# A change to a kernel

A Trainium2 kernel in raw Bass for eight cores. Each change is traced through the code before it is run; then its result is given, and at the end why.

## The inputs

From the reference program:

~~~python
D_MODEL = 1024
BATCH = 8
SEQ = 2048
DEPTH = 4
GRID_W = 64
CTX_LEN = 256
N_MIXERS = 3
Q_BLOCK = 128
ROPE_THETA = 10000.0
LN_EPS = 1e-5
RMS_EPS = 1e-6
NEG_INF = -1e30
A_HEADS = 8
A_KV_HEADS = 2
A_HEAD_DIM = 128
B_HEADS = 16
B_KV_HEADS = 4
B_HEAD_DIM = 64
WINDOW = 128
C_HEADS = 8
C_HEAD_DIM = 64
N_GROUPS = 4
EXPERTS_PER_GROUP = 8
EXPERT_FF = 512
TOP_K = 2
N_A = (DEPTH + 2) // 3
N_B = (DEPTH + 1) // 3
N_C = DEPTH // 3
DEEPNORM_ALPHA = (2.0 * DEPTH) ** 0.25
DEEPNORM_BETA = (8.0 * DEPTH) ** -0.25
kernel_name = 'hybrid_diffusion_backbone'
def setup_inputs(seed: int = 0) -> dict:
    key = jax.random.key(seed)
    ks = iter(jax.random.split(key, 32))
    D = D_MODEL
    def nrm(shape, scale):
        return jax.random.normal(next(ks), shape, jnp.float32) * scale
    a_qkv = (A_HEADS + 2 * A_KV_HEADS) * A_HEAD_DIM
    b_qkv = (B_HEADS + 2 * B_KV_HEADS) * B_HEAD_DIM
    c_qkv = 3 * 2 * C_HEADS * C_HEAD_DIM
    n_exp = N_GROUPS * EXPERTS_PER_GROUP
    return {
        'x': nrm((BATCH, SEQ, D), 1.0),
        'c': nrm((BATCH, D), 1.0),
        'ctx': nrm((BATCH, CTX_LEN, D), 1.0),
        'c_ctx': nrm((D,), 1.0),
        'w_mod': nrm((DEPTH, D, 6 * D), 0.5 * D ** -0.5),
        'b_mod': nrm((DEPTH, 6 * D), 0.02),
        'ln_gain': 1.0 + nrm((DEPTH, 2, D), 0.02),
        'ln_bias': nrm((DEPTH, 2, D), 0.02),
        'a_w_qkv': nrm((N_A, D, a_qkv), D ** -0.5),
        'a_q_gain': 1.0 + nrm((N_A, A_HEAD_DIM), 0.02),
        'a_k_gain': 1.0 + nrm((N_A, A_HEAD_DIM), 0.02),
        'a_w_o': nrm((N_A, A_HEADS * A_HEAD_DIM, D), DEEPNORM_BETA * (A_HEADS * A_HEAD_DIM) ** -0.5),
        'b_w_qkv': nrm((N_B, D, b_qkv), D ** -0.5),
        'b_sink': nrm((N_B, B_HEADS), 0.5),
        'b_w_o': nrm((N_B, B_HEADS * B_HEAD_DIM, D), DEEPNORM_BETA * (B_HEADS * B_HEAD_DIM) ** -0.5),
        'c_w_qkv': nrm((N_C, D, c_qkv), D ** -0.5),
        'c_lam_q1': nrm((N_C, C_HEAD_DIM), 0.1),
        'c_lam_k1': nrm((N_C, C_HEAD_DIM), 0.1),
        'c_lam_q2': nrm((N_C, C_HEAD_DIM), 0.1),
        'c_lam_k2': nrm((N_C, C_HEAD_DIM), 0.1),
        'c_subln_gain': 1.0 + nrm((N_C, 2 * C_HEAD_DIM), 0.02),
        'c_w_o': nrm((N_C, 2 * C_HEADS * C_HEAD_DIM, D), DEEPNORM_BETA * (2 * C_HEADS * C_HEAD_DIM) ** -0.5),
        'moe_w_group': nrm((DEPTH, D, N_GROUPS), D ** -0.5),
        'moe_b_group': nrm((DEPTH, N_GROUPS), 0.01),
        'moe_w_expert': nrm((DEPTH, D, n_exp), D ** -0.5),
        'moe_b_expert': nrm((DEPTH, n_exp), 0.01),
        'moe_w_gate': nrm((DEPTH, N_GROUPS, EXPERTS_PER_GROUP, D, EXPERT_FF), D ** -0.5),
        'moe_w_up': nrm((DEPTH, N_GROUPS, EXPERTS_PER_GROUP, D, EXPERT_FF), D ** -0.5),
        'moe_w_down': nrm((DEPTH, N_GROUPS, EXPERTS_PER_GROUP, EXPERT_FF, D), DEEPNORM_BETA * EXPERT_FF ** -0.5),
    }
~~~

## The kernel

This version passes the check below. Parts that the changes do not touch are left out, as marked.

~~~python
import contextlib
import itertools
import math
import numpy as np
import concourse.bass as bass
import concourse.mybir as mybir
from concourse.bass_utils import run_bass_kernel_spmd
F32 = mybir.dt.float32
BF16 = mybir.dt.bfloat16
I32 = mybir.dt.int32
AF = mybir.ActivationFunctionType
ALU = mybir.AluOpType
AX = mybir.AxisListType
D = 1024
SEQ = 2048
NCTX = 256
NT = SEQ + NCTX
NTILE = NT // 128
DEPTH = 4
ALPHA = (2.0 * DEPTH) ** 0.25
LN_EPS = 1e-5
RMS_EPS = 1e-6
# ... lines 23 to 35 stand in the diff
        self.ring = ring
        self.reg = None
        self.eng = eng
        self.fn = fn
        self.deps = deps
        self.dma = dma
# ... lines 42 to 45 left out
        self.bg = False
class Prog:
    ENGS = ("pe", "act", "dve", "pool", "sp")
# ... lines 49 to 57 left out
    def add(self, eng, fn, r=(), w=(), dma=False, bg=False, ring=None):
# ... lines 59 to 72 left out
        ring = ring or eng
        op = _Op(eng, fn, deps, dma, idx, ring)
        op.bg = bg
# ... lines 76 to 97 left out
    def pe(self, fn, r=(), w=()):
        return self.add("pe", fn, r, w)
    def act(self, fn, r=(), w=()):
        return self.add("act", fn, r, w)
    def dve(self, fn, r=(), w=()):
        return self.add("dve", fn, r, w)
    def pool(self, fn, r=(), w=()):
        return self.add("pool", fn, r, w)
    def dma(self, eng, fn, r=(), w=(), bg=False, ring=None):
        return self.add(eng, fn, r, w, dma=True, bg=bg, ring=ring)
    def emit(self):
# ... lines 109 to 124 left out
        for op in ops:
            if op.dma:
# ... lines 127 to 129 left out
                op.dsem = (op.ring, n % rl)
# ... lines 131 to 139 left out
        with contextlib.ExitStack() as es:
            csem = {e: es.enter_context(nc.semaphore("s_" + e)) for e in self.ENGS}
            dsem = {}
            for e in dcount:
                for k in range(min(ring_len(e), dcount[e])):
                    dsem[(e, k)] = es.enter_context(nc.semaphore("d_%s_%d" % (e, k)))
# ... lines 146 to 212 left out
            def _(eng):
                run("pe", eng)
            @block.scalar
            def _(eng):
                run("act", eng)
            @block.vector
            def _(eng):
                run("dve", eng)
            @block.gpsimd
            def _(eng):
                run("pool", eng)
            @block.sync
            def _(eng):
                run("sp", eng)
def _consts():
# ... lines 228 to 238 left out
    def tab(hd):
        nf = hd // 4
        t = np.arange(SEQ)
        row = (t // 64).astype(np.float32)
# ... lines 243 to 272 left out
INPUT_SHAPES = {
# ... lines 274 to 284 left out
def build_nc(n_layers=DEPTH):
    nc = bass.Bass("TRN2", target_bir_lowering=False)
    I = {k: nc.dram_tensor(k, v, F32, kind="ExternalInput").ap() for k, v in INPUT_SHAPES.items()}
    out = nc.dram_tensor("out", [SEQ, D], F32, kind="ExternalOutput").ap()
    xs = nc.dram_tensor("xs_scr", [NT, D], F32, kind="Internal").ap()
    md = nc.dram_tensor("md_scr", [4, 2, 6 * D], F32, kind="Internal").ap()
    hd_ = nc.dram_tensor("h_scr", [NT, D], BF16, kind="Internal").ap()
    ys = nc.dram_tensor("y_scr", [MAXB * 128, D], F32, kind="Internal").ap()
    wc = [nc.dram_tensor("wc_scr%d" % k, [32, 128, WSLOT], BF16, kind="Internal").ap() for k in range(n_layers)]
    base = [16512]
    def alloc(name, shape, dt, off=None):
        nbytes = int(np.prod(shape[1:])) * (2 if dt == BF16 else 4)
        if off is None:
            off = base[0]
            base[0] += (nbytes + 63) // 64 * 64
        return nc.alloc_sbuf_tensor_at(name, shape, dt, offset=off)
# ... lines 301 to 307 left out
    modT = alloc("modT", [128, 8, 8], F32)
    small = alloc("small", [128, 64], F32)
    esb = alloc("esb", [128, 16], F32)
    lnp = alloc("lnp", [128, 2, D], F32)
    gb = alloc("gb", [128, 2, D], F32)
    wr = alloc("wr", [128, 8, 36], F32)
    brb = alloc("brb", [128, 36], F32)
# ... lines 315 to 319 left out
    btab = alloc("btab", [1, 68, 4], I32)
    rscr = alloc("rscr", [128, 64], F32)
    onesF = alloc("onesF", [1, 128], F32)
    W0 = base[0]
    KB = 1024
# ... lines 325 to 329 left out
    lamv = alloc("lamv", [128, 4, 64], F32, W0 + 66 * KB)
    zt = alloc("zt", [128, D], F32, W0 + 67 * KB)
    wv = alloc("wv", [128, 8, 512], BF16, W0 + 58 * KB)
    hT = alloc("hT", [128, 8, NT], BF16, W0 + 72 * KB)
    qT = alloc("qT", [128, 8, NT], BF16, W0 + 108 * KB)
    wbuf = alloc("wbuf", [128, NSLOT * WSLOT], BF16, W0)
# ... lines 336 to 340 left out
    M0 = W0 + 144 * KB
    wring = [alloc("wring%d" % i, [128, 8, 128], BF16, M0 + 2 * KB * i) for i in range(4)]
    w_o = alloc("w_o", [128, 8, D], BF16, M0)
    hF = [alloc("hF%d" % i, [128, D], F32, W0 + 72 * KB + 4 * KB * i) for i in range(2)]
    hB = [alloc("hB%d" % i, [128, 8, 128], BF16, W0 + 80 * KB + 2 * KB * i) for i in range(2)]
    Lall = alloc("Lall", [128, NTILE, 36], F32, M0 + 28 * KB)
    xg = [alloc("xg%d" % i, [128, D], BF16, M0 + 2 * KB * i) for i in range(4)]
    xT = [alloc("xT%d" % i, [128, 8, 128], BF16, M0 + 8 * KB + 2 * KB * i) for i in range(2)]
    sil = [alloc("sil%d" % i, [128, 512], F32, M0 + 12 * KB + 2 * KB * i) for i in range(2)]
    hid = [alloc("hid%d" % i, [128, 4, 128], BF16, M0 + 16 * KB + KB * i) for i in range(2)]
    hidT = [alloc("hidT%d" % i, [128, 4, 128], BF16, M0 + 18 * KB + KB * i) for i in range(2)]
    yo = [alloc("yo%d" % i, [128, D], F32, M0 + 20 * KB + 4 * KB * i) for i in range(2)]
    rA = [alloc("rA%d" % i, [128, NTILE, 32], F32, M0 + 2304 * i) for i in range(6)]
    rB = [alloc("rB%d" % i, [128, NTILE], F32, M0 + 6 * 2304 + 128 * i) for i in range(16)]
    rC = [alloc("rC%d" % i, [128, 32, NTILE], F32, M0 + 16 * KB + 2304 * i) for i in range(2)]
    rI = [alloc("rI%d" % i, [128, 2, NTILE], I32, M0 + 21 * KB + 256 * i) for i in range(4)]
    rE = [alloc("rE%d" % i, [128, 32], F32, M0 + 22 * KB + 128 * i) for i in range(8)]
    bM = alloc("bM", [128, NTILE, 32], BF16, M0 + 23 * KB)
    rG = alloc("rG", [128, 5, NTILE, 4], F32, M0 + 24 * KB + 512)
    assert NSLOT * WSLOT * 2 <= 120 * KB
    ohr = alloc("ohr", [128, 2 * NTILE, 128], BF16, W0 + 120 * KB)
    ohq = alloc("ohq", [128, 2 * NTILE, MAXB], BF16, W0 + 120 * KB + 9216)
    ohx = alloc("ohx", [128, 2 * NTILE, 2, MAXB], BF16, W0 + 120 * KB + 9216 + 4864)
    S = [alloc("S%d" % i, [128, 512], F32, M0 + 18 * KB + 2 * KB * i) for i in range(4)]
# ... lines 365 to 371 stand in the diff
    m_sb = alloc("m_sb", [2, 6 * D], F32, W0 + 32 * KB)
    bm = alloc("bm", [2, 6 * D], F32, W0 + 56 * KB)
    psall = nc.alloc_psum_tensor("psall", [128, 4096], F32)
    ps = [psall[:, i * 512:(i + 1) * 512] for i in range(8)]
    PS = ["ps%d" % i for i in range(8)]
    P = Prog(nc)
    P.dma("sp", lambda e: e.dma_start(out=identF[:], in_=I["k_ident"]), w=["identF"])
    P.dma("pool", lambda e: e.dma_start(out=rt128[:], in_=I["k_rt128"]), w=["rt128"])
    P.dma("pool", lambda e: e.dma_start(out=rt64[:], in_=I["k_rt64"]), w=["rt64"])
    P.dve(lambda e: e.memset(ones_bf[:], 1.0), w=["ones_bf"])
    P.dve(lambda e: e.memset(onesF[:], 1.0), w=["onesF"])
    P.dma("sp", lambda e: e.dma_start(out=aux[:], in_=I["k_aux"]), w=["aux"])
    P.dma("pool", lambda e: e.dma_start(out=ltri[:], in_=I["k_aux"][:, 128:256]), w=["ltri"])
    P.dma("pool", lambda e: e.dma_start(out=identB[:], in_=I["k_ident"]), w=["identB"])
    P.dma("sp", lambda e: e.dma_start(out=cT[:, :, 0], in_=I["c"].rearrange("(c p) -> p c", p=128)), w=["cT"])
    P.dma("sp", lambda e: e.dma_start(out=cT[:, :, 1], in_=I["c_ctx"].rearrange("(c p) -> p c", p=128)), w=["cT"])
    P.act(lambda e: e.activation(out=sT[:], in_=cT[:], func=AF.Silu), r=["cT"], w=["sT"])
    cnt = 0
    for i in range(n_layers):
        for r_ in range(2):
            P.dma("sp", lambda e, i=i, r_=r_: e.dma_start(out=bm[r_:r_ + 1, :], in_=I["b_mod"][i:i + 1, :]), w=["bm"])
        for j in range(12):
            s = cnt % 2
            cnt += 1
            P.dma("sp", lambda e, i=i, j=j, s=s: e.dma_start(
                out=wm[s][:], in_=I["w_mod"][i][:, j * 512:(j + 1) * 512].rearrange("(c p) n -> p c n", p=128)),
# ... lines 398 to 402 left out
                     r=["sT", "wm%d" % s], w=[PS[j % 2]])
            P.dve(lambda e, j=j, pb=pb: e.tensor_tensor(out=m_sb[0:2, j * 512:(j + 1) * 512], in0=pb[0:2, :],
                                                        in1=bm[0:2, j * 512:(j + 1) * 512], op=ALU.add),
# ... lines 406 to 418 stand in the diff
                out=modT[:, slot, :], in_=md[i][row, v * D:(v + 1) * D].rearrange("(c p) -> p c", p=128)),
                r=["md%d" % i], w=["modT%d" % slot])
        for slot in (1, 3):
            P.dve(lambda e, slot=slot: e.tensor_scalar(out=modT[:, slot, :], in0=modT[:, slot, :], scalar1=1.0,
# ... lines 423 to 432 stand in the diff
        for h in range(2):
            P.dve(lambda e, h=h: e.bn_stats(out=st6[:, h, :], in_=src[:, h * 512:(h + 1) * 512]), r=[nm_src], w=["st6" + z])
        P.dve(lambda e: e.bn_aggr(out=rscr[:, o + 12:o + 14], in_=rscr[:, o:o + 12]), r=["st6" + z], w=["mv" + z])
        P.act(lambda e: e.activation(out=rscr[:, o + 14:o + 15], in_=rscr[:, o + 13:o + 14], func=AF.Ln, bias=small[:, 0:1], scale=1.0),
              r=["mv" + z, "small"], w=["sd" + z])
        P.act(lambda e: e.activation(out=rscr[:, o + 15:o + 16], in_=rscr[:, o + 14:o + 15], func=AF.Exp, scale=-0.5), r=["sd" + z], w=["rstd" + z])
    def ln_apply(t, src, dst, nm_src, nm_dst):
        o, z = 32 * (t % 2), "_%d" % (t % 2)
        P.dve(lambda e: e.tensor_scalar(out=rscr[:, o + 16:o + 17], in0=rscr[:, o + 12:o + 13], scalar1=rscr[:, o + 15:o + 16], scalar2=-1.0,
# ... lines 442 to 449 stand in the diff
            P.pe(lambda e, c=c, pb=pb: e.transpose(out=pb[:, (c % 4) * 128:(c % 4 + 1) * 128],
                                                   in_=src[:, c * 128:(c + 1) * 128], identity=identF[:]),
                 r=[nm_src, "identF"], w=[PS[pb2 + c // 4]])
        for c in range(8):
# ... lines 454 to 485 stand in the diff
        while cvq and cvq[0][0] <= i:
            conv_one()
    nblk = [0]
    def gather_tile(t):
        k = t % 4
        for q in range(2):
            P.dma("pool", lambda e, q=q: e.indirect_dma_start(
                out=yg[:, k, q, :], out_offset=None, in_=ys,
                in_offset=bass.IndirectOffsetOnAxis(ap=dest[:, q, t:t + 1], axis=0)),
                r=["dest"] + ["ys_%d" % b for b in range(nblk[0])], w=["yg%d_%d" % (k, q)])
    def load_x1(t):
        P.dma("sp", lambda e: e.dma_start(out=cx[t % 5][:], in_=xs[t * 128:(t + 1) * 128, :]), r=["xs_%d" % t], w=["cx%d" % (t % 5)])
    def combine_tile(t):
        k = t % 4
        row = 0 if t < 16 else 1
# ... lines 501 to 507 left out
        y0, y1 = yg[:, k, 0, :], yg[:, k, 1, :]
        n0, n1, xn = "yg%d_0" % k, "yg%d_1" % k, "cx%d" % (t % 5)
        P.dve(lambda e: e.tensor_scalar(out=y0, in0=y0, scalar1=wts[:, 0, t:t + 1], scalar2=None, op0=ALU.mult),
# ... lines 511 to 517 stand in the diff
    P.dve(lambda e: e.memset(small[:, 0:1], LN_EPS), w=["small"])
    P.dve(lambda e: e.memset(small[:, 1:2], RMS_EPS), w=["small"])
    def layer(i):
        kind, jj = i % 3, i // 3
# ... lines 522 to 554 stand in the diff
        for t in range(NTILE + lag):
            if t < NTILE:
                p1a_a(t)
            if 1 <= t < NTILE + 1:
                p1a_n(t - 1)
            if t >= lag:
# ... lines 561 to 582 stand in the diff
                  r=["small"], w=["small"])
            P.dma("sp", lambda e: e.dma_start(out=small[:, 7:8], in_=I["c_subln_gain"][0].rearrange("(p o) -> p o", o=1)), w=["small"])
            P.dve(lambda e: e.tensor_scalar(out=small[:, 7:8], in0=small[:, 7:8], scalar1=1.0 - lam_init, scalar2=None, op0=ALU.mult),
                  r=["small"], w=["small"])
        if i == 0:
            P.pool(lambda e: e.memset(zt[:], 0.0), w=["zt"])
            for b in range(32, MAXB):
                P.dma("sp", lambda e, b=b: e.dma_start(out=ys[b * 128:(b + 1) * 128, :], in_=zt[:]), r=["zt"], w=["ys_%d" % b])
# ... lines 591 to 596 left out
            bidx[0] = (bidx[0] + 1) % 6
            return Bs[bidx[0]], "B%d" % bidx[0]
        wcnt = [0]
        def load_wchunk(cols_list):
# ... lines 601 to 608 stand in the diff
        def proj_fm(wt, wnm, dstT, dst_c, dst_nm, mode):
            for (t0, n) in ST:
                if t0 >= SEQ and False:
                    continue
# ... lines 613 to 619 stand in the diff
                for kc in range(8):
                    P.pe(lambda e, kc=kc, pA=pA, t0=t0, n=n: e.matmul(pA[:, 0:n], lhsT=wt[:, kc, :], rhs=hT[:, kc, t0:t0 + n],
                                                                     start=(kc == 0), stop=(kc == 7)),
                         r=[wnm, wnm + "b"] + hT_names(t0, n), w=[nA])
                dst = dstT[:, dst_c, t0:t0 + n]
                dnm = "%s_%d_%d" % (dst_nm, dst_c, t0)
                if mode in ("A_q", "A_k"):
                    gcol = small[:, 2:3] if mode == "A_q" else small[:, 3:4]
# ... lines 628 to 632 left out
                    P.act(lambda e, qg=qg, pA=pA, n=n, gcol=gcol: e.activation(out=qg[:, 0:n], in_=pA[:, 0:n], func=AF.Identity, scale=gcol),
                          r=[nA, "small"], w=[qgn])
                    rs, rsn = nS()
                    P.act(lambda e, rs=rs, pB=pB, n=n: e.activation(out=rs[:, 0:n], in_=pB[:, 0:n], func=AF.Ln, scale=1.0 / 128,
                                                                   bias=small[:, 1:2]), r=[nB_, "small"], w=[rsn])
# ... lines 638 to 654 left out
                else:
# ... lines 656 to 668 left out
                    else:
                        P.act(lambda e, pA=pA, n=n, dst=dst: e.activation(out=dst, in_=pA[:, 0:n], func=AF.Identity), r=[nA], w=[dnm])
        def names_fm(nm, c, t0, n):
            res = []
            for (a, b) in ST:
                if a < t0 + n and t0 < a + b:
                    res.append("%s_%d_%d" % (nm, c, a))
            return res
        def plan(g):
            if kind == 0:
                ch = [([(0, (4 * g + j) * 128, 128)], qT, 4 * g + j, "qT", "A_q") for j in range(4)]
                ch.append(([(0, 1024 + g * 128, 128)], kT, 0, "kT", "A_k"))
            elif kind == 1:
# ... lines 682 to 684 left out
                ch = [([(0, (4 * g + j) * 128, 128)], qT, 4 * g + j, "qT", "rope") for j in range(4)]
                ch += [([(0, 1024 + (4 * g + j) * 128, 128)], kT, j, "kT", "rope") for j in range(4)]
            return ch
# ... lines 688 to 695 stand in the diff
            todo = [c[0] for c in chunks[3:]]
            if g == 0 and kind == 1:
                P.pool(lambda e: e.memset(Vb[:], 1.0), w=["Vb_%d" % t for t in range(NTILE)])
            load_wv(g)
            for ci, (cols, dstT, dc, dnm, mode) in enumerate(chunks):
                wt, wnm = ahead.pop(0)
                if todo:
                    ahead.append(load_wchunk(todo.pop(0)))
                proj_fm(wt, wnm, dstT, dc, dnm, mode)
            if g == 0:
# ... lines 706 to 716 stand in the diff
                          r=[pvn], w=["Vb_%d" % t])
                else:
# ... lines 719 to 725 stand in the diff
                conv_time(i, us)
                G = len(groups)
                pts = {}
                def qk(gi):
                    ents, c0, c1, ri = groups[gi]
                    b0 = 2 * (gi % 2)
                    bn = [PS[b0], PS[b0 + 1]]
                    for s_, ent in enumerate(ents):
                        lhs, rhs, names = qk_fn(ent)
                        P.pe(lambda e, s_=s_, lhs=lhs, rhs=rhs: e.matmul(ps[b0 + s_][:, c0:c1], lhsT=lhs, rhs=rhs[:, c0:c1], start=True, stop=True),
# ... lines 736 to 740 left out
                    src = psall[:, b0 * 512:(b0 + 2) * 512].rearrange("p (a b) -> p a b", a=2)
                    P.act(lambda e: e.activation(out=pt[:, :, c0:c1], in_=src[:, :, c0:c1], func=AF.Exp, scale=scale), r=bn, w=pn)
# ... lines 743 to 747 left out
                def pv(gi):
                    ents, c0, c1, ri = groups[gi]
# ... lines 750 to 771 left out
            if kind == 0:
                for j in range(4):
                    h = 4 * g + j
                    for (t0, n) in ST:
                        if t0 >= SEQ and not need_ctx:
                            continue
                        kcs = lat_kcs if t0 < SEQ else ctx_kcs
                        a = acnt[0] % 2
                        acnt[0] += 1
                        ob, zb = 4 + a, 6 + a
                        qn = "qT_%d_%d" % (h, t0)
                        def out_fn(h=h, t0=t0, n=n, ob=ob, zb=zb, qn=qn):
# ... lines 784 to 796 left out
            elif kind == 1:
                for qc in range(4 * g, 4 * g + 4):
                    kvl = (qc - 4 * g) // 2
                    for ti, (t0, n) in enumerate(ST):
# ... lines 801 to 812 left out
                        def out_fn(qc=qc, t0=t0, n=n, obs=obs, qn=qn):
# ... lines 814 to 828 left out
            else:
                for j in range(4):
                    h = 4 * g + j
                    for (t0, n) in ST:
                        if t0 >= SEQ and not need_ctx:
                            continue
                        kcs = lat_kcs if t0 < SEQ else ctx_kcs
                        a = acnt[0] % 2
                        acnt[0] += 1
                        zb = 6 + a
                        qn = "qT_%d_%d" % (h, t0)
                        def out_fn(h=h, t0=t0, n=n, zb=zb, qn=qn):
                            S0, S1, S2, S3_ = S
                            P.dve(lambda e: e.tensor_copy(out=S2[:, 0:n], in_=ps[4][:, 0:n]), r=[PS[4]], w=["S2"])
                            P.act(lambda e: e.activation(out=S3_[:, 0:n], in_=ps[5][:, 0:n], func=AF.Identity, scale=small[:, 6:7]),
                                  r=[PS[5], "small"], w=["S3"])
                            P.act(lambda e: e.activation(out=S0[:, 0:n], in_=ps[zb][:, 0:n], func=AF.Ln), r=[PS[zb] + "_0", PS[zb] + "_1"], w=["S0"])
# ... lines 846 to 848 left out
                            for u, (ra, rb) in enumerate(((S0, S1), (S1, S0))):
# ... lines 850 to 854 left out
                                  r=["S2", "S3"], w=[qn])
                        attend([([(kc, 0), (kc, 1)], 0, n, None) for kc in kcs],
                               lambda ent, j=j, h=h, t0=t0, n=n, qn=qn: (
# ... lines 858 to 864 stand in the diff
                    h = 4 * g + j
                    for (t0, n) in ST:
                        if t0 >= SEQ and not need_ctx:
# ... lines 868 to 871 left out
                        onm = "qT_%d_%d" % (h, t0)
# ... lines 873 to 876 left out
                        P.act(lambda e, rs=rs, pb=pb, n=n: e.activation(out=rs[:, 0:n], in_=pb[:, 0:n], func=AF.Ln, scale=1.0 / 128, bias=small[:, 1:2]),
                              r=[pbn, "small"], w=[rsn])
                        P.act(lambda e, rs=rs, n=n: e.activation(out=rs[:, 0:n], in_=rs[:, 0:n], func=AF.Exp, scale=-0.5), r=[rsn], w=[rsn])
                        P.dve(lambda e, rs=rs, h=h, t0=t0, n=n: e.scalar_tensor_tensor(out=qT[:, h, t0:t0 + n], in0=qT[:, h, t0:t0 + n], scalar=small[:, 7:8],
# ... lines 881 to 901 stand in the diff
            for half in range(2):
                py, pyn = ps[half], PS[half]
                for c in range(8):
                    P.pe(lambda e, c=c, py=py, t=t, half=half: e.matmul(py[:], lhsT=qT[:, c, t * 128:(t + 1) * 128],
                                                                         rhs=w_o[:, c, half * 512:(half + 1) * 512],
                                                                         start=(c == 0), stop=(c == 7)),
# ... lines 908 to 914 stand in the diff
                      r=[tbn, "xt%d" % s], w=["xr%d" % (t % 4)])
        def p3_ln(t):
            nm = "xr%d" % (t % 4)
            ln_apply(t, xr[t % 4][:], xr[t % 4][:], nm, nm)
            P.dma("sp", lambda e: e.dma_start(out=xs[t * 128:(t + 1) * 128, :], in_=xr[t % 4][:]), r=[nm], w=["xs_%d" % t])
        def load_hrow(row):
            for q, v in ((0, 4), (1, 3)):
                P.dma("sp", lambda e, q=q, v=v: e.dma_start(
# ... lines 923 to 931 stand in the diff
            if t == 16:
                load_hrow(1)
            P.dve(lambda e: e.scalar_tensor_tensor(out=hF[k][:], in0=hrow[:, 0, :], scalar=1.0, in1=xr[t % 4][:], op0=ALU.add, op1=ALU.mult),
# ... lines 935 to 937 left out
            P.act(lambda e: e.activation(out=hB[k][:], in_=hF[k][:].rearrange("p (k c) -> p c k", c=8), func=AF.Identity),
                  r=["hF%d" % k], w=["hB%d" % k])
            P.dma("sp", lambda e: e.dma_start(out=hd_[t * 128:(t + 1) * 128, :], in_=hB[k][:].rearrange("p c k -> p (c k)")),
                  r=["hB%d" % k], w=["hd_%d" % t])
            pb2 = 2 + 2 * k
            for c in range(8):
                pb = ps[pb2 + c // 4]
                P.pe(lambda e, c=c, pb=pb: e.transpose(out=pb[:, (c % 4) * 128:(c % 4 + 1) * 128],
                                                       in_=hF[k][:, c * 128:(c + 1) * 128], identity=identF[:]),
                     r=["hF%d" % k, "identF"], w=[PS[pb2 + c // 4]])
            P.dve(lambda e: e.tensor_copy(out=hTf[:, 0:4, :], in_=ps[pb2][:].rearrange("p (c n) -> p c n", c=4)),
                  r=[PS[pb2]], w=["hTf_0"])
            P.act(lambda e: e.activation(out=hTf[:, 4:8, :], in_=ps[pb2 + 1][:].rearrange("p (c n) -> p c n", c=4), func=AF.Identity),
                  r=[PS[pb2 + 1]], w=["hTf_1"])
            pr, prn = ps[6 + k], PS[6 + k]
# ... lines 953 to 959 stand in the diff
                ln_stats(t, xr[t % 4][:], "xr%d" % (t % 4))
            if 1 <= t < n_tok_tiles + 1:
                p3_ln(t - 1)
            if t >= 2:
                p3_b(t - 2)
        P.barrier()
        NB = MAXB if need_ctx else 63
# ... lines 967 to 972 stand in the diff
        load_ln(i, 1)
        route(n_tok_tiles, NB)
        moe(NB, i)
        P.barrier()
    btw = [None]
    def route(T, NB):
# ... lines 979 to 985 left out
        def red(out, a, op):
            dv(lambda e: e.tensor_reduce(out=out, in_=a, axis=AX.X, op=op))
        def b3(x, n):
            return x.unsqueeze(2).broadcast_to([128, T, n])
# ... lines 990 to 1026 left out
        for q, (c0, w_) in enumerate(cuts):
# ... lines 1028 to 1043 left out
        tt(Pre, Pre, Rk, ALU.add, r=["Rk"])
# ... lines 1045 to 1098 left out
    def moe(NB, li):
# ... lines 1100 to 1114 left out
        def gath(j):
            k = j % 4
            P.dma("pool", lambda e: e.indirect_dma_start(out=xg[k][:], out_offset=None, in_=hd_,
                                                         in_offset=bass.IndirectOffsetOnAxis(ap=lst[:, j:j + 1], axis=0)),
                  r=["lst"] + ["hd_%d" % t for t in range(comb_tiles[0])], w=["xg%d_%d" % (li, k)], bg=True, ring="gx%d" % li)
        def wload(j):
            def go(e):
                if "r" not in preg:
                    preg["r"] = [e.alloc_register("wl%d_%d" % (z, li)) for z in range(3)]
                e.reg_load(preg["r"], btab[0:1, j, 0:3])
                ve, vf, vs = (e.snap(preg["r"][0], min_val=0, max_val=31), e.snap(preg["r"][1], min_val=0, max_val=1),
                              e.snap(preg["r"][2], min_val=0, max_val=(NSLOT - 1) * WSLOT))
                src = wc[li][bass.ds(ve, 1)].rearrange("o p n -> (o p) n")
                ins = e.dma_start(out=wbuf[:, bass.ds(vs, WSLOT)], in_=src, cond=vf)
                drop(e, vs, 0)
# ... lines 1130 to 1136 stand in the diff
                P.pe(lambda e, c=c: e.transpose(out=ps[6].bitcast(BF16)[:, c * 128:(c + 1) * 128], in_=xg[k][:, c * 128:(c + 1) * 128], identity=identB[:]),
                     r=["xg%d_%d" % (li, k), "identB"], w=[PS[6]])
            src = ps[6].bitcast(BF16)
            P.act(lambda e: e.activation(out=xT[x][:].rearrange("p c n -> p (c n)"), in_=src, func=AF.Identity), r=[PS[6]], w=["xT%d" % x])
        def stB(j):
            x = j % 2
            deps = ["Ws%d" % ex for ex in range(min(j + 1, NSLOT))] + (["Wt%d" % j] if j >= NSLOT else [])
            for q in range(2):
                pb, pn = ps[2 * q + x], PS[2 * q + x]
                for c in range(8):
                    def f(e, q=q, c=c, pb=pb):
                        if q == 0 and c == 0:
                            if "p" not in preg:
                                preg["p"] = [e.alloc_register("ws%d_%d" % (z, li)) for z in range(3)]
# ... lines 1151 to 1189 left out
        for j in range(NB + 1):
# ... lines 1191 to 1198 left out
            if 1 <= j and j - 1 + NSLOT < NB:
                at(j - 1 + NSLOT, wload)
            if j + 4 < NB:
                at(j + 4, gath)
        P.cur = None
    for i_ in range(n_layers):
        layer(i_)
    for t in range(17):
        if t < 16:
# ... lines 1208 to 1214 stand in the diff
        P.emit()
    return nc
_CONSTS = None
def kernel(**inputs):
    global _CONSTS
    if _CONSTS is None:
        _CONSTS = _consts()
    nc = build_nc()
    shared = {}
    for k, shp in INPUT_SHAPES.items():
        if k in ("x", "c", "ctx"):
            continue
        src = _CONSTS[k] if k.startswith("k_") else inputs[k]
        shared[k] = np.ascontiguousarray(np.asarray(src, dtype=np.float32)).reshape(shp)
# ... lines 1229 to 1237 left out
~~~

## The check

Each version is built for the chip and then run in the instruction-level simulator with its race detector on. The run must end, and the outputs must be finite and agree with the reference within bounds. A version can fail by a data race, a semaphore race, a deadlock, NaN or inf, wrong values, a read of memory that it has not written, or a refusal by the build. The simulator fills memory that was never written with NaN and refuses most reads of bytes that still belong to an earlier tile. The race detector takes semaphore waits and drains, with what follows from them, as order. Queue order serves between TensorE's matmuls and transposes, except in the row-tile case below; on another engine it does not order a compute instruction's write after an earlier compute instruction's read, whatever the distance. It also counts as data races, when nothing orders them, two engines on one PSUM bank and 32-partition quadrant, reads included; two matmuls from different row tiles of one tiling mode into one bank and quadrant; and two Pool instructions in which different Q7 cores both read or both write the same 16 partitions, the cores being counted from each operand's start partition. A wait on an engine's compute instruction covers its earlier compute instructions. Most reads of SBUF or PSUM bytes last written under another tensor's name are refused, padding included.

## Change 1, to the kernel above

~~~diff
--- before.py
+++ after.py
@@ -23,13 +23,13 @@
 THETA = 10000.0
 ST = [(0, 512), (512, 512), (1024, 512), (1536, 512), (2048, 256)]
 DMA_RING = 8
-RING_OF = {"conv": 3}
+RING_OF = {"conv": 6}
 def ring_len(name):
     return RING_OF.get(name, DMA_RING)
 MAXB = 67
 WSLOT = 12288
 NSLOT = 5
-CONV_US = 9.0
+CONV_US = 8.5
 class _Op:
     __slots__ = ("eng", "fn", "deps", "dma", "sig", "dsem", "dval", "idx", "bg", "ring", "reg")
     def __init__(self, eng, fn, deps, dma, idx, ring):
@@ -365,7 +365,7 @@
     hTf = alloc("hTf", [128, 8, 128], F32, M0 + 18 * KB + 2 * KB * 3)
     Ball = alloc("Ball", [128, 6, 512], BF16, M0 + 26 * KB)
     Bs = [Ball[:, i, :] for i in range(6)]
-    xt = [alloc("xt%d" % i, [128, D], F32, M0 + 32 * KB + 4 * KB * i) for i in range(2)]
+    xt = [alloc("xt%d" % i, [128, D], F32, o) for i, o in enumerate((M0 + 32 * KB, M0 + 36 * KB, W0 + 48 * KB, W0 + 52 * KB))]
     end = M0 + 40 * KB
     assert end <= 229344, end
     wm = [alloc("wm%d" % i, [128, 8, 512], F32, W0 + 16 * KB * i) for i in range(2)]
@@ -406,13 +406,9 @@
                   r=[PS[j % 2], "bm"], w=["m_sb"])
         P.dma("sp", lambda e, i=i: e.dma_start(out=md[i], in_=m_sb[0:2, :]), r=["m_sb"], w=["md%d" % i])
     P.barrier()
-    def bcast_row(dst_fn, n, src_row, dst_names):
-        P.dma("sp", lambda e: e.dma_start(out=xt[1][0:1, 0:n], in_=src_row.rearrange("(o n) -> o n", o=1)), w=["xt1"])
-        for c0 in range(0, n, 512):
-            w_ = min(512, n - c0)
-            P.pe(lambda e, c0=c0, w_=w_: e.matmul(ps[7][:, 0:w_], lhsT=onesF[0:1, :], rhs=xt[1][0:1, c0:c0 + w_], start=True, stop=True),
-                 r=["xt1", "onesF"], w=[PS[7]])
-            P.act(lambda e, c0=c0, w_=w_: e.activation(out=dst_fn(c0, w_), in_=ps[7][:, 0:w_], func=AF.Identity), r=[PS[7]], w=dst_names)
+    prol = [True]
+    def bcast_row(dst_ap, src_row, name, r=()):
+        P.dma("sp", lambda e: e.dma_start(out=dst_ap, in_=src_row.rearrange("(o n) -> o n", o=1).broadcast_to([128, src_row.shape[0]])), r=r, w=[name])
     def load_mod(i):
         for slot, (v, row) in enumerate([(0, 0), (1, 0), (0, 1), (1, 1)]):
             P.dma("sp", lambda e, slot=slot, v=v, row=row: e.dma_start(
@@ -423,10 +419,10 @@
                                                        scalar2=None, op0=ALU.add), r=["modT%d" % slot], w=["modT%d" % slot])
     def load_gate(i, v):
         for row in range(2):
-            bcast_row(lambda c0, w_, row=row: gb[:, row, c0:c0 + w_], D, md[i][row, v * D:(v + 1) * D], ["gb"])
+            bcast_row(gb[:, row, :], md[i][row, v * D:(v + 1) * D], "gb%d" % row, r=["md%d" % i])
     def load_ln(i, j):
-        bcast_row(lambda c0, w_: lnp[:, 0, c0:c0 + w_], D, I["ln_gain"][i, j, :], ["lnp"])
-        bcast_row(lambda c0, w_: lnp[:, 1, c0:c0 + w_], D, I["ln_bias"][i, j, :], ["lnp"])
+        bcast_row(lnp[:, 0, :], I["ln_gain"][i, j, :], "lnp0")
+        bcast_row(lnp[:, 1, :], I["ln_bias"][i, j, :], "lnp1")
     def ln_stats(t, src, nm_src):
         o, z = 32 * (t % 2), "_%d" % (t % 2)
         st6 = rscr[:, o:o + 12].rearrange("p (a b) -> p a b", a=2)
@@ -442,8 +438,8 @@
                                         op0=ALU.mult, op1=ALU.mult), r=["mv" + z, "rstd" + z], w=["nb" + z])
         P.act(lambda e: e.activation(out=dst, in_=src, func=AF.Identity, scale=rscr[:, o + 15:o + 16], bias=rscr[:, o + 16:o + 17]),
               r=[nm_src, "rstd" + z, "nb" + z], w=[nm_dst])
-        P.pool(lambda e: e.tensor_tensor(out=dst, in0=dst, in1=lnp[:, 0, :], op=ALU.mult), r=[nm_dst, "lnp"], w=[nm_dst])
-        P.pool(lambda e: e.tensor_tensor(out=dst, in0=dst, in1=lnp[:, 1, :], op=ALU.add), r=[nm_dst, "lnp"], w=[nm_dst])
+        P.pool(lambda e: e.tensor_tensor(out=dst, in0=dst, in1=lnp[:, 0, :], op=ALU.mult), r=[nm_dst, "lnp0"], w=[nm_dst])
+        P.pool(lambda e: e.tensor_tensor(out=dst, in0=dst, in1=lnp[:, 1, :], op=ALU.add), r=[nm_dst, "lnp1"], w=[nm_dst])
     def build_hT_tile(src, nm_src, t, sc_slot, sh_slot, pb2):
         for c in range(8):
             pb = ps[pb2 + c // 4]
@@ -454,32 +450,51 @@
             pb = ps[pb2 + c // 4]
             pin = pb[:, (c % 4) * 128:(c % 4 + 1) * 128]
             dst = hT[:, c, t * 128:(t + 1) * 128]
-            if c % 2 == 0:
+            if c < 4:
                 P.act(lambda e, pin=pin, dst=dst, c=c: e.activation(out=dst, in_=pin, func=AF.Identity,
                                                                     scale=modT[:, sc_slot, c:c + 1],
                                                                     bias=modT[:, sh_slot, c:c + 1]),
-                      r=[PS[pb2 + c // 4], "modT%d" % sc_slot, "modT%d" % sh_slot], w=["hT_%d" % t])
+                      r=[PS[pb2 + c // 4], "modT%d" % sc_slot, "modT%d" % sh_slot], w=["hT_%d_0" % t])
             else:
                 P.dve(lambda e, pin=pin, dst=dst, c=c: e.tensor_scalar(out=dst, in0=pin, scalar1=modT[:, sc_slot, c:c + 1],
                                                                        scalar2=modT[:, sh_slot, c:c + 1], op0=ALU.mult,
                                                                        op1=ALU.add),
-                      r=[PS[pb2 + c // 4], "modT%d" % sc_slot, "modT%d" % sh_slot], w=["hT_%d" % t])
+                      r=[PS[pb2 + c // 4], "modT%d" % sc_slot, "modT%d" % sh_slot], w=["hT_%d_1" % t])
     def hT_names(t0, n):
-        return ["hT_%d" % t for t in range(t0 // 128, (t0 + n) // 128)]
+        return ["hT_%d_%d" % (t, z) for t in range(t0 // 128, (t0 + n) // 128) for z in range(2)]
     def wsrc_of(i):
         return [I["moe_w_gate"][i].rearrange("g e (p c) n -> (g e) p (c n)", c=8),
                 I["moe_w_up"][i].rearrange("g e (p c) n -> (g e) p (c n)", c=8),
                 I["moe_w_down"][i].rearrange("g e (p c) n -> (g e) p (c n)", c=4)]
-    cvq = [(i, e, q) for i in range(n_layers) for e in range(32) for q in range(3)]
+    KCOLS = {0: 1536, 1: 1536, 2: 3072}
+    wq_s = [None] + [nc.dram_tensor("wq_scr%d" % k, [128, 8 * KCOLS[k % 3]], BF16, kind="Internal").ap() for k in range(1, n_layers)]
+    wo_s = [None] + [nc.dram_tensor("wo_scr%d" % k, [128, 8 * D], BF16, kind="Internal").ap() for k in range(1, n_layers)]
+    cvq = []
+    for i_ in range(n_layers):
+        if i_:
+            wi = [I["a_w_qkv"], I["b_w_qkv"], I["c_w_qkv"]][i_ % 3][i_ // 3].rearrange("(c p) n -> p c n", p=128)
+            wo_i = [I["a_w_o"], I["b_w_o"], I["c_w_o"]][i_ % 3][i_ // 3].rearrange("(c p) n -> p c n", p=128)
+            nk = KCOLS[i_ % 3]
+            for c in range(0, 8, 2):
+                cvq.append((i_ - 1, wq_s[i_][:, c * nk:(c + 2) * nk].rearrange("p (c n) -> p c n", c=2), wi[:, c:c + 2, :], "wqs%d" % i_))
+            for c in range(0, 8, 4):
+                cvq.append((i_ - 1, wo_s[i_][:, c * D:(c + 4) * D].rearrange("p (c n) -> p c n", c=4), wo_i[:, c:c + 4, :], "wos%d" % i_))
+        for ex in range(32):
+            for q in range(3):
+                cvq.append((i_, wc[i_][ex][:, q * 4096:(q + 1) * 4096], wsrc_of(i_)[q][ex], "wc_%d_%d" % (i_, ex)))
     cvt = [0.0]
     def conv_one():
-        i, ex, q = cvq.pop(0)
-        src = wsrc_of(i)[q][ex]
-        P.dma("pool", lambda e: e.dma_start(out=wc[i][ex][:, q * 4096:(q + 1) * 4096], in_=src), w=["wc_%d_%d" % (i, ex)], bg=True, ring="conv")
+        _, dst, src, nm = cvq.pop(0)
+        P.dma("pool", lambda e: e.dma_start(out=dst, in_=src, **({"max_dma_last_dim": 4096} if nm[1] == "c" else {})), w=[nm + "_%d" % len(cvq)], bg=True, ring="conv")
+        cvn.setdefault(nm, []).append(nm + "_%d" % len(cvq))
+    cvn = {}
     def conv_time(i, us):
         cvt[0] += us
         while cvt[0] >= CONV_US:
             cvt[0] -= CONV_US
+            conv_some(i, 1)
+    def conv_some(i, k):
+        for _ in range(k):
             if cvq and cvq[0][0] <= i + 1:
                 conv_one()
     def conv_flush(i):
@@ -511,7 +526,7 @@
               r=[n0, "wts"], w=[n0])
         P.dve(lambda e: e.scalar_tensor_tensor(out=y0, in0=y1, scalar=wts[:, 1, t:t + 1], in1=y0, op0=ALU.mult, op1=ALU.add),
               r=[n0, n1, "wts"], w=[n0])
-        P.dve(lambda e: e.tensor_tensor(out=y0, in0=y0, in1=gb[:, row, :], op=ALU.mult), r=[n0, "gb"], w=[n0])
+        P.dve(lambda e: e.tensor_tensor(out=y0, in0=y0, in1=gb[:, row, :], op=ALU.mult), r=[n0, "gb%d" % row], w=[n0])
         P.dve(lambda e: e.scalar_tensor_tensor(out=cx[t % 5][:], in0=cx[t % 5][:], scalar=ALPHA, in1=y0, op0=ALU.mult, op1=ALU.add),
               r=[n0, xn], w=[xn])
     comb_tiles = [0]
@@ -522,33 +537,43 @@
         last = (i == DEPTH - 1)
         need_ctx = not last
         n_tok_tiles = NTILE if need_ctx else 16
-        wqkv = [I["a_w_qkv"], I["b_w_qkv"], I["c_w_qkv"]][kind][jj]
-        wo_d = [I["a_w_o"], I["b_w_o"], I["c_w_o"]][kind][jj]
+        if i == 0:
+            wqkv = I["a_w_qkv"][0].rearrange("(c p) n -> p c n", p=128)
+            wo_d = I["a_w_o"][0].rearrange("(c p) n -> p c n", p=128)
+        else:
+            wqkv = wq_s[i].rearrange("p (c n) -> p c n", c=8)
+            wo_d = wo_s[i].rearrange("p (c n) -> p c n", c=8)
         hd = 128 if kind == 0 else 64
         scale = hd ** -0.5
         rt = rt128 if kind == 0 else rt64
         rtn = "rt128" if kind == 0 else "rt64"
         tabd = I["k_tabA"] if kind == 0 else I["k_tabB"]
-        load_mod(i)
-        if i > 0:
+        if i == 0:
+            load_mod(0)
+        else:
             P.barrier()
-        def p1a_a(t):
-            conv_time(i, 5.0 if i == 0 else 0.0)
-            s = t % 2
+        def x_load(t):
             if i == 0:
                 src_d = I["x"][t * 128:(t + 1) * 128, :] if t < 16 else I["ctx"][(t - 16) * 128:(t - 15) * 128, :]
-                P.dma("sp", lambda e, s=s, src_d=src_d: e.dma_start(out=xt[s][:], in_=src_d), w=["xt%d" % s])
+            else:
+                src_d = xs[t * 128:(t + 1) * 128, :]
+            P.dma("sp", lambda e: e.dma_start(out=xt[t % 4][:], in_=src_d), r=["xs_%d" % t], w=["xt%d" % (t % 4)])
+        def p1a_a(t):
+            if i == 0:
+                for u in ([0, 1, 2] if t == 0 else [t + 2]):
+                    if u < NTILE:
+                        x_load(u)
             else:
                 combine_tile(t)
                 ln_stats(t, cx[t % 5][:], "cx%d" % (t % 5))
         def p1a_n(t):
-            s = t % 2
+            s = t % 4
             if i > 0:
                 ln_apply(t, cx[t % 5][:], xt[s][:], "cx%d" % (t % 5), "xt%d" % s)
                 P.dma("sp", lambda e, s=s, t=t: e.dma_start(out=xs[t * 128:(t + 1) * 128, :], in_=xt[s][:]),
                       r=["xt%d" % s], w=["xs_%d" % t])
         def p1a_b(t):
-            s = t % 2
+            s = t % 4
             lat = t < 16
             build_hT_tile(xt[s][:], "xt%d" % s, t, 1 if lat else 3, 0 if lat else 2, 2 * (t % 2))
         lag = 1 if i == 0 else 2
@@ -561,22 +586,30 @@
                 p1a_b(t - lag)
         P.barrier()
         P.dma("sp", lambda e: e.dma_start(out=cosT[:], in_=tabd[0]), w=["cosT"])
+        load_gate(i, 2)
+        load_ln(i, 0)
+        P.dma("sp", lambda e: e.dma_start(out=wr[:, :, 0:4], in_=I["moe_w_group"][i].rearrange("(c p) n -> p c n", p=128)), w=["wr0"])
+        P.dma("sp", lambda e: e.dma_start(out=wr[:, :, 4:36], in_=I["moe_w_expert"][i].rearrange("(c p) n -> p c n", p=128)), w=["wr1"])
+        bcast_row(brb[:, 0:4], I["moe_b_group"][i, :], "brb0")
+        bcast_row(brb[:, 4:36], I["moe_b_expert"][i, :], "brb1")
+        if i + 1 < n_layers:
+            load_mod(i + 1)
         P.dma("sp", lambda e: e.dma_start(out=sinT[:], in_=tabd[1]), w=["sinT"])
         if kind == 0:
             P.dma("sp", lambda e: e.dma_start(out=small[:, 2:3], in_=I["a_q_gain"][jj].rearrange("(p o) -> p o", o=1)), w=["small"])
             P.dma("sp", lambda e: e.dma_start(out=small[:, 3:4], in_=I["a_k_gain"][jj].rearrange("(p o) -> p o", o=1)), w=["small"])
         elif kind == 1:
-            bcast_row(lambda c0, w_: esb[:, c0:c0 + w_], 16, I["b_sink"][0, :], ["esb"])
+            bcast_row(esb[:], I["b_sink"][0, :], "esb")
             P.act(lambda e: e.activation(out=esb[:], in_=esb[:], func=AF.Exp), r=["esb"], w=["esb"])
             P.dma("pool", lambda e: e.dma_start(out=maskb[:], in_=I["k_mask"]), w=["maskb"])
         else:
             lam_init = 0.8 - 0.6 * math.exp(-0.3 * i)
             for q_, nm in enumerate(["c_lam_q1", "c_lam_k1", "c_lam_q2", "c_lam_k2"]):
-                bcast_row(lambda c0, w_, q_=q_: lamv[:, q_, c0:c0 + w_], 64, I[nm][0, :], ["lamv"])
-            P.dve(lambda e: e.tensor_tensor(out=lamv[:, 0, :], in0=lamv[:, 0, :], in1=lamv[:, 1, :], op=ALU.mult), r=["lamv"], w=["lamv"])
-            P.dve(lambda e: e.tensor_tensor(out=lamv[:, 2, :], in0=lamv[:, 2, :], in1=lamv[:, 3, :], op=ALU.mult), r=["lamv"], w=["lamv"])
-            P.dve(lambda e: e.tensor_reduce(out=small[:, 4:5], in_=lamv[:, 0, :], axis=AX.X, op=ALU.add), r=["lamv"], w=["small"])
-            P.dve(lambda e: e.tensor_reduce(out=small[:, 5:6], in_=lamv[:, 2, :], axis=AX.X, op=ALU.add), r=["lamv"], w=["small"])
+                bcast_row(lamv[:, q_, :], I[nm][0, :], "lamv%d" % q_)
+            P.dve(lambda e: e.tensor_tensor(out=lamv[:, 0, :], in0=lamv[:, 0, :], in1=lamv[:, 1, :], op=ALU.mult), r=["lamv0", "lamv1"], w=["lamv0"])
+            P.dve(lambda e: e.tensor_tensor(out=lamv[:, 2, :], in0=lamv[:, 2, :], in1=lamv[:, 3, :], op=ALU.mult), r=["lamv2", "lamv3"], w=["lamv2"])
+            P.dve(lambda e: e.tensor_reduce(out=small[:, 4:5], in_=lamv[:, 0, :], axis=AX.X, op=ALU.add), r=["lamv0"], w=["small"])
+            P.dve(lambda e: e.tensor_reduce(out=small[:, 5:6], in_=lamv[:, 2, :], axis=AX.X, op=ALU.add), r=["lamv2"], w=["small"])
             P.act(lambda e: e.activation(out=small[:, 4:6], in_=small[:, 4:6], func=AF.Exp), r=["small"], w=["small"])
             P.dve(lambda e: e.tensor_tensor(out=small[:, 6:7], in0=small[:, 5:6], in1=small[:, 4:5], op=ALU.subtract), r=["small"], w=["small"])
             P.dve(lambda e: e.tensor_scalar(out=small[:, 6:7], in0=small[:, 6:7], scalar1=-lam_init, scalar2=None, op0=ALU.add),
@@ -601,8 +634,8 @@
             s = wcnt[0] % 4
             wcnt[0] += 1
             for (d0, s0, n) in cols_list:
-                P.dma("pool", lambda e, s=s, d0=d0, s0=s0, n=n: e.dma_start(
-                    out=wring[s][:, :, d0:d0 + n], in_=wqkv[:, s0:s0 + n].rearrange("(c p) n -> p c n", p=128)),
+                P.dma("sp" if i else "pool", lambda e, s=s, d0=d0, s0=s0, n=n: e.dma_start(
+                    out=wring[s][:, :, d0:d0 + n], in_=wqkv[:, :, s0:s0 + n]), r=cvn.get("wqs%d" % i, []),
                     w=["wring%d%s" % (s, "b" if d0 else "")])
             return wring[s], "wring%d" % s
         pcnt = [0]
@@ -613,7 +646,7 @@
                 is_ctx = t0 >= SEQ
                 a = pcnt[0] % 2
                 pcnt[0] += 1
-                conv_time(i, 4.5 * n / 512)
+                conv_time(i, 3.2 * n / 512)
                 pA, nA = ps[a], PS[a]
                 pB, nB_ = ps[2 + a], PS[2 + a]
                 pC, nC = ps[4 + a], PS[4 + a]
@@ -688,8 +721,8 @@
         vcols, vsrc0, vstep = ((128, 1280, 128), (128, 1280, 128), (512, 2048, 512))[kind]
         def load_wv(g):
             vsrc = vsrc0 + g * vstep
-            P.dma("pool", lambda e: e.dma_start(
-                out=wv[:, :, 0:vcols], in_=wqkv[:, vsrc:vsrc + vcols].rearrange("(c p) n -> p c n", p=128)), w=["wv"])
+            P.dma("sp" if i else "pool", lambda e: e.dma_start(
+                out=wv[:, :, 0:vcols], in_=wqkv[:, :, vsrc:vsrc + vcols]), r=cvn.get("wqs%d" % i, []), w=["wv"])
         ahead = [load_wchunk(c[0]) for c in plan(0)[0:3]]
         for g in range(2):
             chunks = plan(g)
@@ -706,11 +739,11 @@
                 ahead = [load_wchunk(c[0]) for c in plan(1)[0:3]]
             for t in range(NTILE):
                 pv, pvn = ps[6 + t % 2], PS[6 + t % 2]
-                conv_time(i, 1.2)
+                conv_time(i, 0.8)
                 for kc in range(8):
                     P.pe(lambda e, kc=kc, pv=pv, t=t, vcols=vcols: e.matmul(pv[:, 0:vcols], lhsT=hT[:, kc, t * 128:(t + 1) * 128],
                                                                              rhs=wv[:, kc, 0:vcols], start=(kc == 0), stop=(kc == 7)),
-                         r=["wv", "hT_%d" % t], w=[pvn])
+                         r=["wv", "hT_%d_0" % t, "hT_%d_1" % t], w=[pvn])
                 if kind == 1:
                     P.act(lambda e, pv=pv, t=t: e.activation(out=Vb[:, t, 0:256].rearrange("p (h d) -> p h d", h=2)[:, :, 0:64],
                                                              in_=pv[:, 0:128].rearrange("p (h d) -> p h d", h=2), func=AF.Identity),
@@ -719,7 +752,7 @@
                     P.act(lambda e, pv=pv, t=t, vcols=vcols: e.activation(out=Vb[:, t, 0:vcols], in_=pv[:, 0:vcols], func=AF.Identity),
                           r=[pvn], w=["Vb_%d" % t])
             if g == 1:
-                P.dma("pool", lambda e: e.dma_start(out=w_o[:], in_=wo_d.rearrange("(c p) n -> p c n", p=128)),
+                P.dma("sp" if i else "pool", lambda e: e.dma_start(out=w_o[:], in_=wo_d), r=cvn.get("wos%d" % i, []),
                       w=["w_o"] + ["wring%d%s" % (z, y) for z in range(4) for y in ("", "b")])
             acnt = [0]
             def attend(groups, qk_fn, pv_fn, z_on, n, obanks, zbank, out_fn, us):
@@ -858,7 +891,7 @@
                                    kT[64 * ent[1]:64 * ent[1] + 64, j, ent[0] * 128:(ent[0] + 1) * 128], qT[64 * ent[1]:64 * ent[1] + 64, h, t0:t0 + n],
                                    names_fm("kT", j, ent[0] * 128, 128) + [qn]),
                                lambda ent, j=j: (Vb[:, ent[0], j * 128:(j + 1) * 128], ["Vb_%d" % ent[0]], ent[1]),
-                               True, n, [4, 5], zb, out_fn, 1.1 * len(kcs) * n / 512)
+                               True, n, [4, 5], zb, out_fn, 1.5 * len(kcs) * n / 512)
             if kind == 2:
                 kk = 0
                 for j in range(4):
@@ -881,21 +914,14 @@
                                                                                        in1=rs[:, 0:n], op0=ALU.mult, op1=ALU.mult),
                               r=[onm, rsn, "small"], w=[onm])
             P.barrier()
-        load_gate(i, 2)
-        load_ln(i, 0)
-        P.dma("sp", lambda e: e.dma_start(out=wr[:, :, 0:4], in_=I["moe_w_group"][i].rearrange("(c p) n -> p c n", p=128)), w=["wr0"])
-        P.dma("sp", lambda e: e.dma_start(out=wr[:, :, 4:36], in_=I["moe_w_expert"][i].rearrange("(c p) n -> p c n", p=128)), w=["wr1"])
-        bcast_row(lambda c0, w_: brb[:, c0:c0 + w_], 4, I["moe_b_group"][i, :], ["brb"])
-        bcast_row(lambda c0, w_: brb[:, 4 + c0:4 + c0 + w_], 32, I["moe_b_expert"][i, :], ["brb"])
+        for u in range(3):
+            x_load(u)
         def p3_a(t):
-            conv_time(i, 16.0)
+            conv_some(i, 1)
             lat = t < 16
-            s = t % 2
-            if i == 0:
-                src_d = I["x"][t * 128:(t + 1) * 128, :] if lat else I["ctx"][(t - 16) * 128:(t - 15) * 128, :]
-            else:
-                src_d = xs[t * 128:(t + 1) * 128, :]
-            P.dma("sp", lambda e, s=s, src_d=src_d: e.dma_start(out=xt[s][:], in_=src_d), r=["xs_%d" % t], w=["xt%d" % s])
+            s = t % 4
+            if t + 3 < n_tok_tiles:
+                x_load(t + 3)
             qn = []
             for c in range(8):
                 qn += names_fm("qT", c, t * 128, 128)
@@ -908,7 +934,7 @@
                          r=["w_o"] + qn, w=[pyn])
                 tb, tbn = S[half], "S%d" % half
                 P.dve(lambda e, tb=tb, py=py, half=half, lat=lat: e.tensor_tensor(out=tb[:], in0=py[:], in1=gb[:, 0 if lat else 1, half * 512:(half + 1) * 512],
-                                                                                   op=ALU.mult), r=[pyn, "gb"], w=[tbn])
+                                                                                   op=ALU.mult), r=[pyn, "gb%d" % (0 if lat else 1)], w=[tbn])
                 P.dve(lambda e, tb=tb, t=t, half=half, s=s: e.scalar_tensor_tensor(out=xr[t % 4][:, half * 512:(half + 1) * 512],
                                                                                     in0=xt[s][:, half * 512:(half + 1) * 512], scalar=ALPHA,
                                                                                     in1=tb[:], op0=ALU.mult, op1=ALU.add),
@@ -923,9 +949,9 @@
                     out=hrow[:, q, :], in_=md[i][row, v * D:(v + 1) * D].rearrange("(o n) -> o n", o=1).broadcast_to([128, D])),
                     r=["md%d" % i], w=["hrow%d" % q])
         def load_static(ex):
-            P.dma("sp", lambda e: e.dma_start(out=wbuf[:, ex * WSLOT:(ex + 1) * WSLOT], in_=wc[i][ex]), r=["wc_%d_%d" % (i, ex)], w=["Ws%d" % ex], bg=True, ring="wld")
+            P.dma("sp", lambda e: e.dma_start(out=wbuf[:, ex * WSLOT:(ex + 1) * WSLOT], in_=wc[i][ex]), r=cvn["wc_%d_%d" % (i, ex)], w=["Ws%d" % ex], bg=True, ring="wld")
         load_hrow(0)
-        for ex in range(3):
+        for ex in range(2):
             load_static(ex)
         def p3_b(t):
             k = t % 2
@@ -953,7 +979,7 @@
             for c in range(8):
                 P.pe(lambda e, c=c, pr=pr: e.matmul(pr[:, 0:36], lhsT=hTf[:, c, :], rhs=wr[:, c, :], start=(c == 0), stop=(c == 7)),
                      r=["hTf_%d" % (c // 4), "wr0", "wr1"], w=[prn])
-            P.dve(lambda e: e.tensor_tensor(out=Lall[:, t, :], in0=pr[:, 0:36], in1=brb[:], op=ALU.add), r=[prn, "brb"], w=["Lall"])
+            P.dve(lambda e: e.tensor_tensor(out=Lall[:, t, :], in0=pr[:, 0:36], in1=brb[:], op=ALU.add), r=[prn, "brb0", "brb1"], w=["Lall"])
         for t in range(n_tok_tiles + 2):
             if t < n_tok_tiles:
                 p3_a(t)
@@ -967,6 +993,7 @@
         nblk[0] = NB
         comb_tiles[0] = n_tok_tiles
         conv_flush(i)
+        load_static(2)
         load_static(3)
         load_static(4)
         load_gate(i, 5)
@@ -1130,7 +1157,7 @@
                 x = src.offset
                 free_vals(e, [x, x * vf, x * vf + vf, x * vf + vf + -1, (x * vf + vf + -1) * 2, ve, vf, vs])
                 return ins
-            P.dma("sp", go, r=["btab"] + ["wc_%d_%d" % (li, ex) for ex in range(32)], w=["Wt%d" % j, "Bk%d" % (j - NSLOT)], bg=True, ring="wld")
+            P.dma("sp", go, r=["btab"] + [z for ex in range(32) for z in cvn["wc_%d_%d" % (li, ex)]], w=["Wt%d" % j, "Bk%d" % (j - NSLOT)], bg=True, ring="wld")
         def stA(j):
             k, x = j % 4, j % 2
             for c in range(8):
@@ -1208,7 +1235,7 @@
             combine_tile(t)
             ln_stats(t, cx[t % 5][:], "cx%d" % (t % 5))
         if t >= 1:
-            u, s = t - 1, (t - 1) % 2
+            u, s = t - 1, (t - 1) % 4
             ln_apply(u, cx[u % 5][:], xt[s][:], "cx%d" % (u % 5), "xt%d" % s)
             P.dma("sp", lambda e, s=s, u=u: e.dma_start(out=out[u * 128:(u + 1) * 128, :], in_=xt[s][:]), r=["xt%d" % s], w=["out_%d" % u])
     with nc.allow_non_contiguous_dma(reason="small per-partition parameter loads"):
~~~

### Trace

1. Hunks in order.
 - The `conv` ring grows 3 to 6, and `CONV_US` goes 9.0 to 8.5.
 - `xt` becomes four buffers, the new two at W0+48 KB and W0+52 KB.
 - `bcast_row` becomes one broadcasting DMA. Names split into `gb0/1`, `lnp0/1`, `brb0/1`, `lamv0..3`.
 - `build_hT_tile` gives c<4 to ACT and c>=4 to DVE, under names `hT_t_0` and `hT_t_1`.
 - `cvq` gains bf16 copies of the qkv and output weights for layers 1 to 3. Conversion names become unique, collected in `cvn`.
 - `x_load` prefetches x. `load_mod(i+1)`, the gates, ln rows, `wr` and `brb` move behind the phase-1 barrier.
 - `wring`, `wv` and `w_o` load on sp for i>0. Time budgets change, and `load_static(2)` moves after `conv_flush`.
 - The final loop uses s modulo 4.

2. Placement of `xt[2]`, `xt[3]`: bytes W0+48..56 KB. In the prologue `m_sb` is 6144*4 = 24 KB at W0+32..56 KB, so they overlap. The last `m_sb` use is the `md` DMA, followed by `P.barrier()` before any `x_load`. A new tile is fully written by its load before the transposes read it, so no stale name is read.

3. Does a weight slot collide in phase 3? A slot is 12288*2 = 24 KB: slot 0 is 0..24, slot 1 is 24..48, slot 2 is 48..72. Only `range(2)` is now loaded before the p3 loop, and slot 2 follows the barrier after it. The old code filled slot 2 during p3 while `xr` and `hrow` were live, so those unseen buffers lie outside 48..72 KB. `hF` starts at 72 and `hB` at 80. The phase-3 placement closes.

4. Phase 1a for i>0 and the final loop: `ln_apply` writes `xt[s]` while `yg` (4*2*4 KB = 32 KB) and `cx` (20 KB) are live. Their allocation lines are left out, so whether either touches 48..56 KB cannot be read here. `hT` starts at 72 KB and does not. Every dynamic load into slot 2 belongs to a block whose PE step lists `Wt%d`, and `P.barrier()` follows `moe`. This place remains an unseen risk.

5. `x_load` rotation in layer 0: t=0 loads tiles 0, 1, 2. t=1 loads 3 into xt3. t=2 loads 4 into xt0, whose readers (transposes of tile 0) were added at t=1 under `xt0`. t=9 loads 11 into xt3, last read for tile 7 at t=8. t=15 loads 17, and t=16 skips 18.
 In p3 the preload is 0..2, and step t loads t+3 into slot (t-1)%4. Its DVE readers were added at step t-1 with `"xt%d" % s`. With 16 tiles the last load is at t=12. Each tile is loaded exactly once.

6. Ordering on `xs`: `x_load` reads `xs_t`, and `p3_ln` later writes `xs_t`. For tile 0 the load precedes the store in program order and is recorded as a reader. For i>0, `p1a_n` wrote `xs_t` under the same name. Prefetching three tiles ahead never passes a store of the same tile.

7. `bcast_row`: `gb[:, row, :]` is [128,1024], and the source row of 1024 is broadcast to [128,1024]. `esb` takes 16, `brb` 4 and 32, `lamv` 64. A DMA source may repeat. Types are F32 on both sides, so sp is legal. The removed PE and ACT work on PS7 and `xt[1]` leaves no consumer waiting on it. `gb%d`, `lnp0/1`, `brb0/1` and `lamv*` appear in every printed reader.

8. Moved loads: does `load_gate(i, 2)` overwrite the previous gate-5 rows too soon? Those are read by `combine_tile` in phase 1a, before the barrier that now precedes the load. `lnp` is likewise last read by Pool in `ln_apply` there. `modT` for i+1 overwrites values read only by `build_hT_tile`, also before that barrier. Its +1 on slots 1 and 3 is applied once per load. Layer 0 calls `load_mod(0)`, and layers 1..3 receive theirs from the previous layer. `wr` and `brb` were last read in the previous layer's p3.

9. hT banks: tile t uses pb2 = 2*(t%2). c 0..3 lie in bank pb2, read only by ACT; c 4..7 lie in bank pb2+1, read only by DVE. No evacuation shares a bank between engines. Readers list both names through `hT_names` and in the V matmul, so each waits for both engines.

10. Conversion queue: layer 0 has 96 entries with key 0, then `wqs1` (4) and `wos1` (2), also key 0; next 96 with key 1, and so on. `conv_flush(0)` pops while key <= 0, so all the `wqs1` and `wos1` copies are added before layer 1. Layer 3's copies carry key 2. `cvn` is defined before any call. The name suffix is `len(cvq)` after the pop, the same in both expressions, so each name is unique.

11. Could `load_static(0)` or `(1)` meet a missing or partial `cvn` list? Six pops are needed. Layer 0 projections give 10 chunks * 4.5 * 3.2 = 144, and V gives 2*18*0.8 = 28.8. That is at least 20 pops before attention. Layer 1 starts after a flush and has at least four chunks per group on the printed planning pattern for kinds 0 and 2; the kind-1 plan is left out. Its V part plus any six full chunks passes the threshold, and layer 0's attention runs ahead too. `wload` and statics 2..4 follow `conv_flush(i)`.

12. Shapes and engines: columns are 12*128 = 1536, 24*64 = 1536 and 3072, matching `KCOLS`. dst `[128, 2, nk]` matches `wi[:, c:c+2, :]`. The output weights are 1024x1024, in halves of four chunks. F32 to bf16 casts stay on pool, as SWDGE requires. The sp loads are bf16 to bf16, and layer 0 keeps pool. `wqkv[:, :, s0:s0+n]` fits `wring[:, :, d0:d0+n]`. `max_dma_last_dim` of 4096 goes to the `wc` copies, whose rows are exactly 4096; the Trainium skill does not say how that argument behaves.

13. Semaphores: the conv ring is `n % rl` over min(6, count) semaphores. Two unordered in-flight DMAs sharing one would make a wait for the first one's count unsafe, but reuse is handled in left-out generic code that takes `ring_len`. Three more semaphores are a small addition. Removing the shared `wc` name drops an ordering only between disjoint 4096-column ranges.

14. Deadlock: each new dependency names an operation added earlier. The sp loads wait on pool conversions or earlier PE readers. No printed line makes a conversion wait for a later sp load.

15. Weighing: no certain fault follows from the printed lines. The riskiest new access is the write of `xt[2]` and `xt[3]` inside slot 2. In p3 it is closed by `for ex in range(2)` with `load_static(2)` after the barrier; in phase 1a it depends on the unseen `yg` and `cx` offsets. The forecast is a pass, with that overlap as the main doubt.

Verdict before the run: it passes the check (chance of passing: 76 in 100).

### Result

The version passed the check. It also gave the right result on a Trainium2 chip.

## Why change 1 passed

A near version failed with a data race:

~~~text
PsumBankConflict: PSUM bank conflict (core 0): DVE READ(psall) and the earlier Activation READ(psall) both use PSUM bank 0, partitions 0-31, and nothing orders them: the earlier instruction is Activation instruction #2 and engine DVE is only synchronized with Activation instructions through #1.
Prior Instruction I-71597 : ACT Activation out=[dt.bfloat16@hT_73_set:[[18432, 128], [1, 128]]] in=[dt.float32@psall_set:[[4096, 128], [1, 128]], dt.float32@modT_50_set:[[64, 128], [1, 1]], dt.float32@modT_50_set+8:[[64, 128], [1, 1]], 0] func=ActivationFunctionType.Identity  update:S[s_act]++1
[cut]
~~~

From that version to this one:

~~~diff
--- before.py
+++ after.py
@@ -451,5 +451,5 @@
             pin = pb[:, (c % 4) * 128:(c % 4 + 1) * 128]
             dst = hT[:, c, t * 128:(t + 1) * 128]
-            if c % 2 == 0:
+            if c < 4:
                 P.act(lambda e, pin=pin, dst=dst, c=c: e.activation(out=dst, in_=pin, func=AF.Identity,
                                                                     scale=modT[:, sc_slot, c:c + 1],
~~~

The easiest break is PSUM evacuation in `build_hT_tile`. The kernel before the change sent even c to ACT and odd c to DVE, both reading one bank, but every copy wrote the one name `"hT_%d"`. Through `add`, whose body is left out, that shared write name likely ordered each copy after the one before.

The change splits the name into `"hT_%d_0"` and `"hT_%d_1"`, so that chain between the engines is gone. `if c < 4:` takes its place. Chunk c sits in `ps[pb2 + c // 4]`, so ACT alone reads bank pb2 and DVE alone reads bank pb2+1.

The near version has the split names with `if c % 2 == 0:`. Its message names Activation #2 reading `psall` with no offset into `hT` with no offset: tile 0, c = 0. The DVE reader of bank 0 is likely c = 1 of that tile. DVE was synchronized only through Activation #1.

The deciding rule is in the message and in the Trainium skill's PSUM page: two engines on one bank and 32-partition quadrant need an order, reads against reads included. By that page the overlap raises a collision error and corrupts reads. The near version's chip behaviour is not run; this version's result on the chip was right.

The trace in hindsight. The forecast was right. Step 9 decided it: c 0 to 3 in bank pb2 for ACT, c 4 to 7 in bank pb2+1 for DVE, with both names in every reader. It did not say that the old shared name had likely been the protection that the change removes. One count in step 11 is false: attention runs inside the loop over g, so only group 0's five chunks and its V part come before the first attention, (72 + 14.4) / 8.5, or 10 pops. The 20 pops are reached before phase 3, where the first static loads stand, so the conclusion that six are reached holds. The doubts in step 4 (offsets of `yg` and `cx` against bytes 48 to 56 KB), step 11 (the left-out kind-1 plan), step 12 (`max_dma_last_dim`) and step 13 (ring reuse in left-out code) rested on unseen lines or unstated behaviour. The pass settles them for the simulator, and the right chip result shows no harm in that run.

To carry over. When a shared dependency name is split between two engines, check that the old name was not what kept their reads of one PSUM bank and quadrant in order, and that each bank now has a single reading engine or another wait.
